# A change to a kernel

A Trainium2 kernel in raw Bass. Each change is traced through the code before it is run; then its result is given, and at the end why.

## The inputs

From the reference program:

~~~python
D_MODEL = 1024
BATCH = 1
SEQ = 512
DEPTH = 2
N_BRANCHES = 4
BRANCH_WIDTH = D_MODEL // 4
HEAD_DIM = 64
N_HEADS = BRANCH_WIDTH // HEAD_DIM
HGRN_CHUNK = 64
IDX_HEADS = 8
IDX_DIM = 32
TOPK_MAX = 256
Q_BLOCK = 128
ROPE_THETA = 10000.0
RWKV_W_LORA = 32
RWKV_A_LORA = 32
RWKV_V_LORA = 32
RWKV_G_LORA = 64
RWKV_COLS = 3 * BRANCH_WIDTH + RWKV_W_LORA + RWKV_A_LORA + RWKV_G_LORA
D_FF = 4 * D_MODEL
NORM_EPS = 1e-6
RWKV_GN_EPS = 64e-5
MASK_VALUE = -1e30
COL_SIZES = (
    BRANCH_WIDTH, BRANCH_WIDTH, BRANCH_WIDTH, BRANCH_WIDTH,
    BRANCH_WIDTH, BRANCH_WIDTH, BRANCH_WIDTH,
    IDX_HEADS * IDX_DIM, IDX_DIM, IDX_HEADS,
    RWKV_COLS,
    BRANCH_WIDTH, BRANCH_WIDTH, BRANCH_WIDTH, N_HEADS,
    N_BRANCHES * D_MODEL,
)
IN_COLS = sum(COL_SIZES)
kernel_name = 'hybrid_gated_hgrn2_dsa_rwkv7_fox'
F32 = jnp.float32
_drawn_inputs = setup_inputs
def setup_inputs(seed: int = 0) -> dict:
    key = jax.random.key(seed)
    ks = jax.random.split(key, 32)
    W = BRANCH_WIDTH
    def nrm(k, shape, scale):
        return scale * jax.random.normal(k, shape, F32)
    def gain(k, n):
        return 1.0 + nrm(k, (DEPTH, n), 0.02)
    return {
        'x': nrm(ks[0], (BATCH, SEQ, D_MODEL), 1.0),
        'norm_mix_pre': gain(ks[1], D_MODEL),
        'norm_mix_post': gain(ks[2], D_MODEL),
        'norm_mlp_pre': gain(ks[3], D_MODEL),
        'norm_mlp_post': gain(ks[4], D_MODEL),
        'w_in': nrm(ks[5], (DEPTH, D_MODEL, IN_COLS), D_MODEL ** -0.5),
        'w_branch': nrm(ks[6], (DEPTH, N_BRANCHES, W, D_MODEL), W ** -0.5),
        'w_out': nrm(ks[7], (DEPTH, D_MODEL, D_MODEL), D_MODEL ** -0.5),
        'hgrn_lb_logits': nrm(ks[8], (DEPTH, W), 1.0),
        'hgrn_norm_w': gain(ks[9], HEAD_DIM),
        'fox_f_bias': 2.0 + nrm(ks[10], (DEPTH, N_HEADS), 0.5),
        'rwkv_mu': jax.random.uniform(ks[11], (DEPTH, RWKV_COLS), F32),
        'rwkv_w0': -3.0 + nrm(ks[12], (DEPTH, W), 1.0),
        'rwkv_w2': nrm(ks[13], (DEPTH, RWKV_W_LORA, W), 0.5 * RWKV_W_LORA ** -0.5),
        'rwkv_a0': nrm(ks[14], (DEPTH, W), 0.5),
        'rwkv_a2': nrm(ks[15], (DEPTH, RWKV_A_LORA, W), RWKV_A_LORA ** -0.5),
        'rwkv_g2': nrm(ks[16], (DEPTH, RWKV_G_LORA, W), RWKV_G_LORA ** -0.5),
        'rwkv_k_k': 0.85 + nrm(ks[17], (DEPTH, W), 0.05),
        'rwkv_k_a': 1.0 + nrm(ks[18], (DEPTH, W), 0.05),
        'rwkv_r_k': nrm(ks[19], (DEPTH, N_HEADS, HEAD_DIM), 0.1),
        'rwkv_ln_w': gain(ks[20], W),
        'rwkv_ln_b': nrm(ks[21], (DEPTH, W), 0.02),
        'rwkv_v0': nrm(ks[22], (DEPTH - 1, W), 0.5),
        'rwkv_v1': nrm(ks[23], (DEPTH - 1, W, RWKV_V_LORA), W ** -0.5),
        'rwkv_v2': nrm(ks[24], (DEPTH - 1, RWKV_V_LORA, W), RWKV_V_LORA ** -0.5),
        'w_up': nrm(ks[25], (DEPTH, D_MODEL, D_FF), D_MODEL ** -0.5),
        'w_down': nrm(ks[26], (DEPTH, D_FF, D_MODEL), D_FF ** -0.5),
    }
def setup_inputs(seed=0):
    import zlib
    import numpy as np
    out = dict(_drawn_inputs(seed))
    spreads = {}
    factors = {'norm_mlp_pre': 2.72,
     'norm_mlp_post': 2.907,
     'hgrn_norm_w': 13.517,
     'rwkv_ln_w': 19.107,
     'rwkv_ln_b': 18.539,
     'norm_mix_post': 2.749,
     'fox_f_bias': 5.521,
     'rwkv_r_k': 4.058}
    for name, (base, spread) in spreads.items():
        noise = np.random.default_rng([zlib.crc32(name.encode()), seed]).standard_normal(out[name].shape)
        drawn = base * np.exp(spread * noise) if base else spread * noise
        out[name] = jnp.asarray(drawn.astype(out[name].dtype))
    for name, factor in factors.items():
        out[name] = (out[name] * factor).astype(out[name].dtype)
    return out
~~~

## The kernel

This version passes the check below. Parts that the changes do not touch are left out, as marked.

~~~python
import numpy as np
import concourse.bass as bass
from concourse import mybir
from contextlib import ExitStack
LAYERS, T, D = 2, 512, 1024
P = 128
KT = D // P
W = D // 4
HD = 64
H = W // HD
NT = T // P
FT = W // P
IH, IDIM, TOPK = 8, 32, min(256, T // 4)
DFF = 4 * D
QUARTERS = 4
EPS, GN_EPS = 1e-6, 64e-5
# ... lines 17 to 54 left out
def schedule():
    reach, taken, gated = {}, {}, {}
    at = 0
    def place(key, steps, limit):
        nonlocal at
        at = max(at, min(at + steps, END[INDEX[limit]]))
# ... lines 61 to 64 left out
        at = max(at, end)
# ... lines 66 to 85 left out
    all_of("C", ("cl", 0))
# ... lines 87 to 98 left out
    all_of("D", ("dv", 1))
# ... lines 100 to 108 left out
        "b_att": (1, 1), "c_start": 8, "c_prep": (4, 4, 4, 20), "c_mask": 3, "c_level": (1, 1), "c_out": (2, 2, 2), "c_norm": 4,
        "d_prep": 4, "d_att": (2, 2)}
REACH, TAKEN_TO, GATED_TO = schedule()
PC, _n = {}, 0
for name, n in (("pre", 8), ("post", 8), ("mpre", 8), ("mpost", 8), ("hgw", 1), ("lb0", 2), ("lb1", 2),
                ("foxb", 1), ("mu", 7), ("w0", 2), ("a0", 2), ("kk", 2), ("ka", 2), ("rk", 2), ("lnw", 2),
                ("lnb", 2), ("v0", 2), ("flag", 1)):
    PC[name] = _n
    _n += n
NPAR = _n
# ... lines 119 to 125 stand in the diff
LEVELS = [2 ** i for i in range(7)]
def constants():
    c = np.zeros((P, NCON), np.float32)
    i, j = np.arange(P)[:, None], np.arange(P)[None, :]
    put = lambda name, v: c.__setitem__((slice(None), slice(CC[name], CC[name] + v.shape[1])), v)
    put("ident", (i == j) * 1.0)
    put("ones", np.ones((P, P)))
    put("blk", (i // HD == j // HD) * 1.0)
    def rot(dim):
        half, r = dim // 2, j % dim
        return np.where((r < half) & (i == j + half), -1.0, 0.0) + np.where((r >= half) & (i == j - half), 1.0, 0.0)
    put("roth", rot(HD))
    put("roti", rot(IDIM))
    put("rep", (i == j % IDIM) * 1.0)
    put("reprot", (rot(IDIM)[:, :IDIM])[:, np.arange(P) % IDIM])
    put("cneg", np.where(j > i, NEG, 0.0))
    put("slt", (i < j) * 1.0)
    put("sle", (i <= j) * 1.0)
    put("sgt", (i > j) * 1.0)
    sel = np.zeros((P, H))
    for h in range(H):
# ... lines 147 to 152 stand in the diff
        same = i // (2 * n) == j // (2 * n)
        m[:, 0, k] = same & (i % (2 * n) < n) & (j % (2 * n) >= n)
        m[:, 1, k] = m[:, 0, k].T
    rope = np.zeros((P, 4, T), np.float32)
    for k, dim in enumerate((HD, IDIM)):
        inv = (1.0 / (np.float32(10000.0) ** (np.arange(0, dim, 2, dtype=np.float32) / np.float32(dim)))).astype(np.float32)
        ang = np.arange(T, dtype=np.float32)[None, :] * inv[:, None]
        rope[:, 2 * k] = np.tile(np.cos(ang), (2 * P // dim, 1))
        rope[:, 2 * k + 1] = np.tile(np.sin(ang), (2 * P // dim, 1))
    return c, m.reshape(P, -1), rope.reshape(P, -1)
# ... lines 163 to 165 left out
    def at(self, layer, k):
        return self.handle, layer * self.per_layer + k
    def up(self, times=1):
        self.count += times
        return self.handle, 1
def trunk_kernel(nc, x_in, wproj, wmerge, wrest, par_in, con_in, mask_in, rope_in, out):
# ... lines 172 to 174 left out
    MUL, ADD, SUB = ALU.mult, ALU.add, ALU.subtract
    ctx = ExitStack()
    with ctx:
# ... lines 178 to 180 left out
        def signal(name, per_layer):
            signals.append(Signal(ctx.enter_context(nc.semaphore(name)), name, per_layer))
            return signals[-1]
        x = sb("x", [P, KT, T])
        hn = [sb(f"hn_{n}", [P, KT, T], f32r) for n in ("hi", "lo")]
        y = [sb(f"y_{n}", [P, 2, FT, T], f32r) for n in ("hi", "lo")]
# ... lines 187 to 189 left out
        slab = sb("slab", [P, 20, FT * T])
        assert nc.sbuf_base == slab0 + 20 * FT * T * 4
        acc = slab[:, 16:20, :].rearrange("p a (t n) -> p (a t) n", n=T)
        mix = slab[:, 0:4, :].rearrange("p a (t n) -> p (a t) n", n=T)
        u = [nc.alloc_sbuf_tensor_at(f"u_{n}", [P, KT, T], f32r, offset=slab0 + (8 + 4 * i) * FT * T * 4)
# ... lines 195 to 198 left out
        tmp = sb("tmp", [P, 4, T])
        rstd = sb("rstd", [P, T])
        small = sb("small", [P, T])
# ... lines 202 to 205 left out
        v1st = sb("v1st", [P, FT, T])
        ps = [ctx.enter_context(nc.psum_tensor(f"bank{i}", [P, 512], f32)) for i in range(8)]
        def S(i, half=None):
            v = slab[:, i, :].rearrange("p (t n) -> p t n", t=FT)
            return v if half is None else v[:, half, :]
        def C(name, lo=0, hi=P, n=P):
            return con[lo:hi, CC[name]:CC[name] + n]
# ... lines 213 to 229 left out
        def half(i):
            return slab[:, i // 2, (i % 2) * T:(i % 2 + 1) * T]
# ... lines 232 to 239 left out
        cleared = ctx.enter_context(nc.semaphore("buffers_cleared"))
        carrier = ctx.enter_context(nc.semaphore("wait_carrier"))
        stored = ctx.enter_context(nc.semaphore("out_stored"))
        rope_in_ = signal("rope_loaded", 16)
        w_arrived = [ctx.enter_context(nc.semaphore(f"weights_arrived_{s}")) for s in range(2)]
        par_loaded = signal("params_loaded", 16)
        x_tiles = signal("x_updated", 2 * KT)
        X0 = KT + 1
        dense_done = signal("dense_done", MLP0 + 16 * QUARTERS)
        w_hi_done = signal("weights_hi_ready", CHUNKS)
        w_split = signal("weights_split", CHUNKS)
        act_took = signal("act_took_dense", ACT0 + 8 * QUARTERS)
        dve_took = signal("dve_took_dense", DVE0 + 8 * QUARTERS)
        dve_step = signal("dve_step", 245)
# ... lines 254 to 260 stand in the diff
        a_prep = signal("a_gate_logit_ready", 1)
        a_ln = signal("a_log_gate_ready", 1)
        a_diff = signal("a_decay_exponents_ready", 8)
        a_exp = signal("a_decays_ready", 9)
        a_ops = signal("a_level_operands_ready", 9)
        a_sc = signal("a_scores_ready", 8 * NT)
        a_sc_used = signal("a_scores_taken", 8 * NT)
        a_tr = signal("a_keys_transposed", 4)
        a_tr_used = signal("a_keys_taken", 4)
        a_o = signal("a_outputs_ready", NT)
        a_o_used = signal("a_outputs_taken", NT)
        a_su = signal("a_state_update_ready", NT)
# ... lines 273 to 280 stand in the diff
        b_iwt = signal("b_index_weights_transposed", 1)
        b_rot = signal("b_rotated", 7)
        b_rep = signal("b_index_key_replicated", 1)
        b_rope = signal("b_rope_done", 7)
        b_ix = signal("b_index_scores_ready", IH * 3)
        b_relu = signal("b_relu_done", IH * 3)
        b_acc = signal("b_index_scores_used", IH * 3)
        b_iwc = signal("b_index_weights_copied", 1)
        at_lg = signal("logits_ready", 32)
        at_mx = signal("logits_masked", 32)
# ... lines 291 to 313 left out
        c_kkr = signal("c_key_rnorm_ready", 1)
# ... lines 315 to 325 left out
        c_xxu = signal("c_level_inverse_taken", 11 * NT)
        c_b = signal("c_rhs_ready", NT)
        c_bu = signal("c_rhs_taken", NT)
        c_u = signal("c_solution_ready", NT)
        c_uu = signal("c_solution_taken", NT)
        c_y = signal("c_outputs_ready", NT)
        c_yu = signal("c_outputs_taken", NT)
        c_s = signal("c_state_update_ready", NT)
        c_st = signal("c_state_ready", NT + 1)
        c_mean = signal("c_mean_ready", 2)
# ... lines 336 to 343 stand in the diff
        y_hi = signal("attention_hi_ready", 2 * NT)
        acc0 = signal("acc_cleared", 1)
        u_ready = signal("hidden_ready", 4 + 8 * QUARTERS)
        block = ctx.enter_context(nc.Block())
        ONCE = 16 * 2
        @block.sync
        def _(sp):
            sp.dma_start(con[:, :], con_in).then_inc(once, 16)
            NM = 2 * len(LEVELS) * P
            sp.dma_start(slab[:, 0:2, :].rearrange("p a n -> p (a n)")[:, 0:NM], mask_in).then_inc(once, 16)
# ... lines 354 to 369 left out
        def _(pe):
# ... lines 371 to 373 left out
            with pe.Fori(0, LAYERS) as L:
# ... lines 375 to 420 left out
                def norm_sum(j, m):
                    pe.wait_ge(*squared.at(L, j * KT + m + 1))
                    mm(ps[4][:, :], C("ones"), tmp[:, m % 2, :], start=m == 0, stop=m == KT - 1).then_inc(*sumsq.up())
# ... lines 424 to 426 left out
                def attention(which, q, k, v, pt):
                    base = 16 * which
                    def logits(i):
# ... lines 430 to 437 left out
                        if not last:
                            ins = mm(ps[4 + i % 2][:, b * P:n], C("ident"), C("cneg"), start=False, stop=True)
# ... lines 440 to 453 left out
                    for i in range(16):
# ... lines 455 to 460 left out
                        for j in range(i // H + 1):
                            ins = pe.transpose(ps[6][:, j * P:(j + 1) * P], S(6 + i % 4 // 2, i % 2)[:, j * P:(j + 1) * P],
                                               C("ident"))
# ... lines 464 to 492 left out
                for c in range(NT):
# ... lines 494 to 497 left out
                    for t in range(FT):
                        ins = pe.transpose(ps[4][:, t * P:(t + 1) * P], S(5)[:, t, c * P:(c + 1) * P], C("ident"))
                    ins.then_inc(*a_tr.up())
                    dense(("a_keys", c + 1))
                AT = [slab[:, 16 + c // 2, (c % 2) * T:(c % 2 + 1) * T] for c in range(NT)]
# ... lines 503 to 524 left out
                for t in range(FT):
                    mm(ps[4 + t][:, :], C("blk"), S(19, t), start=True, stop=True).then_inc(*a_ss.up())
# ... lines 527 to 530 left out
                for tt in range(NT):
                    ins = pe.transpose(ps[7][:, tt * P:(tt + 1) * P], small[:, tt * P:(tt + 1) * P], C("ident"))
                ins.then_inc(*b_iwt.up())
                for r, (src, t, con_name) in enumerate(((8, 0, "roth"), (8, 1, "roth"), (9, 0, "roth"), (9, 1, "roth"),
# ... lines 535 to 537 left out
                    mm(ps[4 + r % 2][:, :], C(con_name), S(src, t), start=True, stop=True).then_inc(*b_rot.up())
                    dense(("b_rope", r))
                mm(ps[6][:, :], C("rep", 0, IDIM), small[0:IDIM, :], start=True, stop=True).then_inc(*b_rep.up())
                pe.wait_ge(*b_rope.at(L, 5))
                mm(ps[4][:, :], C("reprot", 0, IDIM), small[0:IDIM, :], start=True, stop=True).then_inc(*b_rot.up())
# ... lines 543 to 558 left out
                dense("C")
# ... lines 560 to 579 left out
                for t in range(FT):
                    pe.wait_ge(*c_sq.at(L, t + 1))
                    mm(ps[6 + t][:, :], C("blk"), S(5, t), start=True, stop=True).then_inc(*c_ss.up())
                dense(("c_prep", 2))
                for t in range(FT):
                    pe.wait_ge(*c_vgs.at(L, 2))
                    pe.wait_ge(*c_sq.at(L, 3 + t))
                    mm(ps[4 + t][:, :], C("blk"), S(0, t), start=True, stop=True).then_inc(*c_ss.up())
# ... lines 588 to 590 left out
                for src in (8, 5, 14):
                    for half in range(2):
                        if n_tr >= 4:
                            pe.wait_ge(*c_tru.at(L, n_tr - 3))
                        for cc in range(2):
                            for t in range(FT):
                                ins = pe.transpose(ps[4 + n_tr % 4][:, cc * 256 + t * P:cc * 256 + (t + 1) * P],
                                                   S(src)[:, t, (2 * half + cc) * P:(2 * half + cc + 1) * P], C("ident"))
# ... lines 599 to 677 left out
                for t in range(FT):
                    mm(ps[4 + t][:, :], C("blk"), S(3, t), start=True, stop=True).then_inc(*c_mean.up())
                dense(("c_norm", 0))
                for t in range(FT):
# ... lines 682 to 684 left out
                    mm(ps[6 + t][:, :], C("blk"), S(5, t), start=True, stop=True).then_inc(*c_var.up())
# ... lines 686 to 690 left out
                dense("D")
# ... lines 692 to 694 left out
                for h in range(H):
                    mm(ps[4 + h][:, :], con[SM_F:SM_F + H, CC["sel"] + h:CC["sel"] + h + 1].to_broadcast([H, P]),
# ... lines 697 to 725 left out
        def _(act):
            fn = act.activation
            def link(ins, sig=act_step):
                ins.then_inc(*sig.up())
                act.wait_ge(*sig.at(L, sig.count))
# ... lines 731 to 733 left out
            with act.Fori(0, LAYERS) as L:
                def hi_part(c):
                    act.wait_ge(w_arrived[c % 2], L * (8 * CHUNKS) + 16 * (c // 2 + 1))
                    if c >= 2:
                        act.wait_ge(*dense_done.at(L, LAST_OF_CHUNK[c - 2] + 1))
                    size = CHM if DENSE[LAST_OF_CHUNK[c]][0].startswith("branch") else CH
                    fn(wsp[0][:, c % 2, 0:size], wsl[:, c % 2, 0:size], ACT.Copy).then_inc(*w_hi_done.up())
                def copy(o_, scale=1.0):
                    return lambda b_: fn(o_, b_, ACT.Copy, scale=scale)
# ... lines 743 to 745 left out
                def forget(i):
                    def go(b_):
                        fn(S(2, i), b_, ACT.Sigmoid)
                        return fn(S(1, i), b_, ACT.Sigmoid, scale=-1.0)
# ... lines 750 to 762 left out
                def take(place_):
                    while place[0] < MLP0:
# ... lines 765 to 782 left out
                            ins = fn(mix[:, i, :], b_, ACT.Copy)
                        else:
                            ins = to_sbuf[name](i)(b_)
                        ins.then_inc(*act_took.up())
                        if gate:
                            act.wait_ge(*dense_done.at(L, d + 2))
                        if CHUNK_OF[d] + 2 < MLP_CHUNK0:
                            hi_part(CHUNK_OF[d] + 2)
                        place[0] = d + 1 + gate
                def norm_hi(j):
# ... lines 793 to 802 stand in the diff
                        b = i // H
                        act.wait_ge(*at_tr.at(L, base + i + 1))
                        fn(S(pt + i % 4 // 2, i % 2)[:, 0:(b + 1) * P], ps[6][:, 0:(b + 1) * P], ACT.Copy)\
                            .then_inc(*at_pt.up())
                        take(("bd"[which] + "_att", i, 1))
                    for i in range(16):
                        b, h = divmod(i, H)
                        n = (b + 1) * P
                        buf = S(6 + i % 4 // 2, i % 2)
                        act.wait_ge(*at_mx.at(L, base + i + 1))
                        fn(buf[:, 0:n], buf[:, 0:n], ACT.Exp, scale=-1.0, bias=col[:, 1, i % 4:i % 4 + 1],
# ... lines 814 to 821 left out
                    act.wait_ge(*at_pv.at(L, which * NT + b + 1))
                    if b == 0 and which:
                        act.wait_ge(*dense_done.at(L, INDEX[("branch1", KT - 1)] + 1))
                    fn(y[0][:, 1, :, b * P:(b + 1) * P], ps[7][:, b % 2 * 256:b % 2 * 256 + 256].rearrange("p (t n) -> p t n", t=FT),
                       ACT.Copy).then_inc(*y_hi.up())
                for m in range(KT):
                    act.wait_ge(*x_tiles.at(L, m + 2))
                    if m >= 2:
                        act.wait_ge(*sumsq.at(L, m - 1))
                    fn(tmp[:, m % 2, :], x[:, m, :], ACT.Square).then_inc(*squared.up())
# ... lines 832 to 841 stand in the diff
                act.wait_ge(*a_prep.at(L, 1))
                fn(S(2), S(2), ACT.Ln).then_inc(*a_ln.up())
                E = slab[:, 5, :]
                take(("a_level", 0))
                for lv in range(1, 8):
                    act.wait_ge(*a_diff.at(L, lv))
                    fn(E, E, ACT.Exp).then_inc(*a_exp.up())
                    take(("a_level", lv))
                act.wait_ge(*a_diff.at(L, 8))
                fn(slab[:, 6, :], slab[:, 2, :], ACT.Exp).then_inc(*a_exp.up())
                fn(slab[:, 5, :], slab[:, 5, :], ACT.Exp).then_inc(*a_exp.up())
                kh_ = slab[:, 7, :].rearrange("p (c n) -> p c n", c=NT)
                for c in range(NT):
                    act.wait_ge(*a_tr.at(L, c + 1))
                    fn(kh_[:, c, :], ps[4][:, 0:256], ACT.Copy).then_inc(*a_tr_used.up())
                    take(("a_keys", c + 1))
                for c in range(NT):
                    act.wait_ge(*a_o.at(L, c + 1))
                    fn(S(18)[:, :, c * P:(c + 1) * P], ps[5][:, 0:256].rearrange("p (t n) -> p t n", t=FT), ACT.Copy)\
                        .then_inc(*a_o_used.up())
                    take(("a_chunk", c))
                act.wait_ge(*a_o_used.at(L, NT))
# ... lines 864 to 872 stand in the diff
                rope_in_.count += 16
                take(("b_rope", 0))
                act.wait_ge(*b_iwt.at(L, 1))
                fn(iw[:, :, :], ps[7][:, :].rearrange("p (t n) -> p t n", t=NT)[:, :, SM_IW:SM_IW + IH], ACT.Copy,
                   scale=1.0 / 16.0).then_inc(*b_iwc.up())
                for r in range(1, 7):
                    take(("b_rope", r))
                n_ix = 0
                for b in range(1, NT):
# ... lines 882 to 891 left out
                take("C")
# ... lines 893 to 895 left out
                for i_ in range(4):
                    t = i_ % 2
                    act.wait_ge(*c_lw.at(L, i_ + 1))
                    if i_ < 2:
                        ins = fn(S(2, t), ps[4 + i_ % 4][:, :], ACT.Sigmoid, bias=pcol("w0", t))
                    else:
                        ins = fn(S(3, t), ps[4 + i_ % 4][:, :], ACT.Sigmoid, bias=pcol("a0", t))
                    ins.then_inc(*c_sg.up())
                take(("c_prep", 0))
                act.wait_ge(*c_vh.at(L, 1))
                fn(S(11, 0)[0:32, :], ps[6][0:32, :], ACT.Copy).then_inc(*c_vhc.up())
                take(("c_prep", 1))
                for t in range(FT):
                    act.wait_ge(*c_vg.at(L, t + 1))
# ... lines 910 to 917 stand in the diff
                fn(slab[:, 7, :], slab[:, 2, :], ACT.Exp)
                fn(col[:, 3, :], col[:, 4, :], ACT.Exp).then_inc(*c_exd.up())
                take(("c_prep", 3))
                tmf = [slab[:, i, :] for i in (1, 2, 4)]
                for n_tr in range(6):
                    act.wait_ge(*c_tr.at(L, n_tr + 1))
                    fn(tmf[n_tr // 2][:, (n_tr % 2) * T:(n_tr % 2 + 1) * T], ps[4 + n_tr % 4][:, :], ACT.Copy)\
                        .then_inc(*c_tru.up())
                X_, XT_, R_ = c_halves[4:7]
# ... lines 927 to 940 left out
                    act.wait_ge(*c_u.at(L, c + 1))
                    fn(R_[:, 256:512], ps[5][:, 0:256], ACT.Copy).then_inc(*c_uu.up())
                    take(("c_out", c, 1))
                    act.wait_ge(*c_y.at(L, c + 1))
                    fn(S(3)[:, :, c * P:(c + 1) * P], ps[6][:, 0:256].rearrange("p (t n) -> p t n", t=FT), ACT.Copy)\
                        .then_inc(*c_yu.up())
                    take(("c_out", c, 2))
                take(("c_norm", 0))
                act.wait_ge(*c_cen.at(L, 1))
# ... lines 950 to 958 stand in the diff
                link(fn(s5, s5, ACT.Exp, scale=-1.0))
                fn(s5, s5, ACT.Ln, bias=C("ones", SM_F, SM_F + H, 1)).then_inc(*d_ln.up())
                take(("d_prep", 0))
                for h in range(H):
                    act.wait_ge(*d_bc.at(L, h + 1))
                    fn(S(14 + h // 2, h % 2), ps[4 + h][:, :], ACT.Copy).then_inc(*d_bcu.up())
# ... lines 965 to 977 stand in the diff
                        c = MLP_CHUNK0 + j
                        act.wait_ge(w_arrived[c % 2], L * (8 * CHUNKS) + q * 128 + 16 * (c // 2 + 1))
                        act.wait_ge(*dense_done.at(L, q * 16 + (MLP0 + j - 1)))
                        fn(wsp[0][:, j % 2, 0:CH], wsl[:, j % 2, 0:CH], ACT.Copy).then_inc(*w_hi_done.up(QUARTERS))
                        if 2 <= j < 10:
                            m = j - 2
                            act.wait_ge(*u_ready.at(L, q * KT + m + 1))
                            fn(tmp[:, m % 4, :], ps[m % 4][:, :], ACT.Relu).then_inc(*act_took.up(QUARTERS))
                for m in range(KT):
                    act.wait_ge(*dve_took.at(L, DVE0 + 8 * 3 + m + 1))
# ... lines 988 to 994 stand in the diff
            pool.wait_ge(once, ONCE)
            pool.sem_inc(w_split.handle, 2)
            with pool.Fori(0, LAYERS) as L:
                def carry_wait():
                    pool.sem_inc(carrier, 1)
                def lo_part(c):
                    pool.wait_ge(*w_hi_done.at(L, c + 1))
                    size = CHM if DENSE[LAST_OF_CHUNK[c]][0].startswith("branch") else CH
                    raw, (hi, lo) = wsl[:, c % 2, 0:size], (w[:, c % 2, 0:size] for w in wsp)
                    pool.tensor_tensor(lo, raw, hi.bitcast(f32), SUB).then_inc(*w_split.up())
                for c in range(MLP_CHUNK0):
                    lo_part(c)
                    for d in range(MLP0):
                        if DENSE[d][0].startswith("branch") and CHUNK_OF[d] == c - 2:
# ... lines 1009 to 1014 left out
                            else:
                                pool.tensor_tensor(acc[:, m, :], acc[:, m, :], tmp[:, 2 + i_ % 2, :], ADD)\
# ... lines 1017 to 1029 left out
        def _(dve):
            tt, ts, stt = dve.tensor_tensor, dve.tensor_scalar, dve.scalar_tensor_tensor
            def link(ins, sig=dve_step):
                ins.then_inc(*sig.up())
                dve.wait_ge(*sig.at(L, sig.count))
            dve.wait_ge(once, ONCE)
            dve.wait_ge(x_loaded, 16)
            dve.wait_ge(cleared, 1)
            NM = 2 * len(LEVELS) * P
            dve.tensor_copy(msk[:, :], slab[:, 0:2, :].rearrange("p a n -> p (a n)")[:, 0:NM]).then_inc(masks_ready, 1)
            dve.wait_ge(masks_ready, 1)
            dve.sem_inc(x_tiles.handle, X0)
            with dve.Fori(0, LAYERS) as L:
# ... lines 1043 to 1049 stand in the diff
                            dve.wait_ge(*h_ready.at(L, n_ - 1))
                        stt(tmp[:, 2 + m % 2, :], x[:, m, :], pcol(gain, m), rstd[:, :], MUL, MUL).then_inc(*h_raw.up())
                        if m:
                            norm_lo(n_ - 1)
                    norm_lo(n_)
                def norm_lo(n_):
                    m = n_ % KT
# ... lines 1057 to 1063 stand in the diff
                        tt(x[:, m, :], x[:, m, :], src[:, m, :], ADD).then_inc(*x_tiles.up())
                    for m in range(KT):
                        stt(src[:, m, :], src[:, m, :], pcol(gain, m), rstd[:, :], MUL, MUL).then_inc(*dve_step.up())
                        if m:
                            add(m - 1)
                    add(KT - 1)
                def split(src, hi, lo, sig):
                    link(dve.tensor_copy(hi, src))
                    tt(lo, src, hi.bitcast(f32), SUB).then_inc(*sig.up())
                place = [0]
# ... lines 1074 to 1099 left out
                link(tt(col[:, 5, 2:4], col[:, 7, 0:2], col[:, 7, 2:4], ADD))
                link(dve.reciprocal(col[:, 5, 4:6], col[:, 5, 2:4]))
                link(stt(lb[:, 0, :], col[:, 7, 2:4], pcol("flag"), col[:, 5, 4:6], MUL, MUL))
                link(ts(lb[:, 1, :], lb[:, 0, :], -1.0, 1.0, MUL, ADD))
                dve.wait_ge(*act_took.at(L, TAKEN_BY["act"][INDEX[("ag", 1)]]))
                for t in range(FT):
                    ins = ts(S(1, t), S(1, t), lb[:, 1, t:t + 1], None, MUL)
                ins.then_inc(*a_ops.up())
                for t in range(FT):
                    ins = ts(S(2, t), S(2, t), lb[:, 1, t:t + 1], lb[:, 0, t:t + 1], MUL, ADD)
                link(ins)
                ts(slab[:, 2, :], slab[:, 2, :], 2.0 ** -63, None, ALU.max).then_inc(*a_prep.up())
# ... lines 1112 to 1114 left out
                for t in range(FT):
                    carry_wait()
                    link(dve.tensor_tensor_scan(S(2, t), con[:, CC["seg"]:CC["seg"] + T], S(2, t), 0.0, MUL, ADD))
                b_, E, q_, k_ = (slab[:, i, :] for i in (2, 5, 0, 1))
                AT = [slab[:, 16 + c // 2, (c % 2) * T:(c % 2 + 1) * T] for c in range(NT)]
                def exponents(n):
                    bb, ee = blocks(b_, n), blocks(E, n)
                    nb = FT * T // (2 * n)
# ... lines 1123 to 1125 left out
                for lv in range(8):
                    if lv < 7:
                        n = LEVELS[lv]
                    for c in range(NT):
                        dve.wait_ge(*a_sc.at(L, lv * NT + c + 1))
                        if lv == 0:
                            tt(heads(AT[c]), heads(ps[4 + c][:, :]), over_heads(C("ident")), MUL).then_inc(*a_sc_used.up())
# ... lines 1133 to 1144 left out
                bc = b_.rearrange("p (b n) -> p b n", n=P)
                tt(slab[:, 5, :].rearrange("p (b n) -> p b n", n=P), bc[:, :, P - 1:P].to_broadcast([P, FT * NT, P]), bc, SUB)\
                    .then_inc(*a_diff.up())
                dve.wait_ge(*a_exp.at(L, 9))
                link(dve.tensor_copy(col[:, 3, :], slab[:, 6, :].rearrange("p (b n) -> p b n", n=P)[:, :, P - 1]))
                tt(slab[:, 6, :], slab[:, 6, :], q_, MUL)
                tt(slab[:, 5, :], slab[:, 5, :], k_, MUL).then_inc(*a_ops.up())
                for c in range(NT):
                    dve.wait_ge(*a_su.at(L, c + 1))
                    for t in range(FT):
# ... lines 1155 to 1165 stand in the diff
                gated("B")
                dve.wait_ge(*act_took.at(L, TAKEN_BY["act"][INDEX[("bv", 1)]]))
                dve.wait_ge(*rope_in_.at(L, 16))
                r_ = 0
                for src, cs in ((S(8), 0), (S(9), 0), (S(11), 1)):
                    for t in range(FT):
                        dve.wait_ge(*b_rot.at(L, r_ + 1))
                        link(tt(S(2, 0), ps[4 + r_ % 2][:, :], S(cs, 1), MUL))
                        link(tt(src[:, t, :], src[:, t, :], S(cs, 0), MUL))
                        link(tt(src[:, t, :], src[:, t, :], S(2, 0), ADD), b_rope)
# ... lines 1176 to 1181 left out
                link(tt(S(2, 1), S(2, 1), S(2, 0), ADD), b_rope)
# ... lines 1183 to 1186 left out
                for b in range(1, NT):
                    n = (b + 1) * P
                    sc = scores(b)
                    for j in range(IH):
                        dve.wait_ge(*b_relu.at(L, n_ix + 1))
                        r9 = S(3, n_ix % 2)[:, 0:n]
                        if j == 0:
                            ins = ts(sc, r9, iw[:, b, j:j + 1], None, MUL)
                        else:
                            ins = stt(sc, r9, iw[:, b, j:j + 1], sc, MUL, ADD)
# ... lines 1197 to 1199 left out
                    link(tt(sc[:, b * P:n], sc[:, b * P:n], C("cneg"), ADD))
# ... lines 1201 to 1214 left out
                for b in range(1, NT):
                    n = (b + 1) * P
                    sc = scores(b)
                    ins = ts(sc, sc, -2e38, NEG, ALU.is_gt, MUL)
                link(ins)
                def softmax(which, bias):
# ... lines 1221 to 1226 left out
                    def probs(i):
# ... lines 1228 to 1230 left out
                        link(dve.reciprocal(col[:, 6, i % 4:i % 4 + 1], col[:, 2, i % 4:i % 4 + 1]))
                        ts(buf, buf, col[:, 6, i % 4:i % 4 + 1], None, MUL).then_inc(*at_p.up())
                    for i in range(16):
# ... lines 1234 to 1240 left out
                        dve.tensor_tensor_reduce(out=buf, in0=ps[4 + i % 2][:, 0:n], in1=bias(b, h, n), scale=-HD ** -0.5,
                                                 scalar=3e38, op0=ADD, op1=ALU.min, accum_out=col[:, 1, i % 4:i % 4 + 1])\
# ... lines 1243 to 1251 left out
                softmax(0, lambda b, h, n: C("cneg") if b == 0 else scores(b))
                gated("C")
                dve.wait_ge(*act_took.at(L, TAKEN_BY["act"][INDEX[("cl", 0)]]))
                for i, (s_, n_) in ((3, (15, 1)), (1, (13, 2)), (2, (14, 2)), (0, (12, 2))):
                    src = S(s_)[:, 0:n_, :]
                    dd = S(0)[:, 0:n_, :]
                    tt(dd[:, :, 1:T], src[:, :, 0:T - 1], src[:, :, 1:T], SUB)
                    link(ts(dd[:, :, 0:1], src[:, :, 0:1], -1.0, None, MUL))
                    for t in range(n_):
                        ins = stt(src[:, t, :], dd[:, t, :], pcol("mu", 2 * i + t), src[:, t, :], MUL, ADD)
                    link(ins, c_mix if i in (3, 2) else dve_step)
                for t in range(FT):
                    ins = ts(S(4, t), S(13, t), pcol("kk", t), None, MUL)
# ... lines 1265 to 1269 left out
                link(ts(slab[:, 2, :], slab[:, 2, :], -float(np.exp(-0.5)), None, MUL))
                for t in range(FT):
                    carry_wait()
                    link(dve.tensor_tensor_scan(S(1, t), con[:, CC["seg"]:CC["seg"] + T], S(2, t), 0.0, MUL, ADD))
                link(ts(slab[:, 0, :], slab[:, 3, :], -1.0, None, ADD))
                for t in range(FT):
                    ins = ts(S(0, t), S(0, t), pcol("ka", t), 1.0, MUL, ADD)
# ... lines 1277 to 1284 left out
                link(tt(slab[:, 14, :], slab[:, 14, :], slab[:, 7, :], ADD))
                dve.tensor_copy(v1st[:, :, :].rearrange("p t n -> p (t n)"), slab[:, 14, :])
                dve.wait_ge(*c_ss.at(L, 2))
                for t in range(FT):
                    ins = ts(S(5, t), ps[6 + t][:, :], 1e-24, None, ALU.max)
# ... lines 1290 to 1294 left out
                fac4 = col[:, 4, :].rearrange("p (t c) -> p t c", t=FT)
                dve.tensor_copy(mid, cc[:, :, P // 2 - 1])
                link(dve.tensor_copy(end, cc[:, :, P - 1]))
                link(tt(cc, cc, mid[:, :, None].to_broadcast([P, FT * NT, P]), SUB))
                tt(slab[:, 2, :], slab[:, 1, :], slab[:, 2, :], SUB)
                link(tt(col[:, 4, :], end, mid, SUB))
                link(tt(fac4[:, :, 0:NT - 1], fac4[:, :, 0:NT - 1], mid4[:, :, 1:NT], ADD), c_ex)
                gated(("c_prep", 2))
                dve.wait_ge(*c_ss.at(L, 4))
# ... lines 1304 to 1309 stand in the diff
                tt(slab[:, 6, :], slab[:, 6, :], slab[:, 12, :], MUL)
                stt(slab[:, 7, :], slab[:, 7, :], -1.0, slab[:, 4, :], MUL, MUL)
                link(tt(slab[:, 5, :], slab[:, 8, :], slab[:, 3, :], MUL))
                link(tt(slab[:, 8, :], slab[:, 8, :], slab[:, 13, :], MUL), c_til)
                link(dve.memset(st[:, :, :], 0.0), c_st)
                gated(("c_prep", 3))
                LTm, MTm, RBm, RKm, X_, XT_, R_, *PPs = c_halves
                dve.wait_ge(*c_tru.at(L, 6))
                link(dve.tensor_copy(heads(PPs[1]), over_heads(C("ident"))))
                for c in range(NT):
# ... lines 1320 to 1323 left out
                    dve.tensor_copy(heads(X_), over_heads(C("ident")))
                    link(dve.tensor_copy(heads(XT_), over_heads(C("ident"))))
                    for i in range(6):
                        dve.wait_ge(*c_m.at(L, 6 * c + i + 1))
                        if i < 4:
                            pair = c_pairs[i // 2].rearrange("p (m t two n) -> p m t two n", m=2, two=2, n=P)
                            mask = C("slt" if i < 2 else "sle")[:, None, None, :].to_broadcast([P, 2, FT, P])
# ... lines 1331 to 1341 left out
                    for lv in range(1, 7):
# ... lines 1343 to 1348 left out
                        link(dve.tensor_copy(heads(PPs[(lv + 1) % 2]), over_heads(C("ident"))))
                        gated(("c_level", c, lv, 1))
                    gated(("c_out", c, 1))
                    dve.wait_ge(*c_s.at(L, c + 1))
                    for t in range(FT):
                        ins = tt(st[:, t, :], st[:, t, :], ps[7][:, t * HD:(t + 1) * HD], ADD)
                    link(ins)
                    for t in range(FT):
                        ins = ts(st[:, t, :], st[:, t, :], col[:, 3, t * NT + c:t * NT + c + 1], None, MUL)
                    link(ins, c_st)
                    gated(("c_out", c, 2))
                dve.wait_ge(*c_mean.at(L, 2))
# ... lines 1361 to 1371 stand in the diff
                link(ins)
                link(tt(slab[:, 3, :], slab[:, 3, :], slab[:, 0, :], ADD))
                dve.wait_ge(*c_g.at(L, 2))
                for t in range(FT):
                    ins = tt(S(3, t), ps[4 + t][:, :], S(3, t), MUL)
                link(ins)
                gated("D")
                dve.wait_ge(*dense_done.at(L, INDEX[("branch0", KT - 1)] + 1))
                split(S(3), y[0][:, 0, :, :], y[1][:, 0, :, :], y_ready)
                f_, t5, c5 = small[SM_F:SM_F + H, :], S(13, 0)[SM_F:SM_F + H, :], S(13, 1)[SM_F:SM_F + H, :]
                link(ts(f_, f_, pcol("foxb", 0, SM_F, SM_F + H), None, ADD))
                stt(t5, f_, -1.0, f_, MUL, ALU.max).then_inc(*d_abs.up())
                link(ts(f_, f_, 0.0, None, ALU.min))
# ... lines 1385 to 1387 left out
                dve.tensor_tensor_scan(c5, C("ones", SM_F, SM_F + H, P)[:, 0:1].to_broadcast([H, T]), t5, 0.0, MUL, ADD)\
# ... lines 1389 to 1399 left out
                with dve.Fori(0, QUARTERS) as q:
                    for m in range(KT):
                        r_ = tmp[:, m % 4, :]
                        dve.wait_ge(*act_took.at(L, q * KT + (ACT0 + m + 1)))
                        def chained(ins, sig=dve_step):
                            per_quarter = 8 * 2 if sig is dve_step else 8
# ... lines 1406 to 1411 left out
                    for m in range(KT):
                        dve.wait_ge(*dense_done.at(L, q * 16 + (MLP0 + 8 + m + 1)))
                        tt(acc[:, m, :], acc[:, m, :], ps[m % 4][:, :], ADD).then_inc(*dve_took.up(QUARTERS))
                dve_step.count += 3 * 16
# ... lines 1416 to 1418 left out
def pack_weights(inputs):
    w_in, w_branch = np.asarray(inputs["w_in"]), np.asarray(inputs["w_branch"])
    w_out, w_up, w_down = (np.asarray(inputs[n]) for n in ("w_out", "w_up", "w_down"))
# ... lines 1422 to 1424 left out
    for l in range(LAYERS):
        wl = w_in[l]
        small = np.zeros((D, P), np.float32)
# ... lines 1428 to 1434 left out
        for n in range(4):
            for i in range(KT):
                cs = slice(P * i, P * (i + 1))
                merge.append(np.concatenate([chunk(wl[:, GATE + n * D:][:, cs]), chunk(w_branch[l, n][:, cs])], axis=1))
        rest += [chunk(w_out[l][:, P * i:P * (i + 1)]) for i in range(KT)]
        for q in range(QUARTERS):
            rest += [chunk(w_up[l][:, D * q + P * i:D * q + P * (i + 1)]) for i in range(KT)]
            rest += [chunk(w_down[l][D * q:D * (q + 1), P * i:P * (i + 1)]) for i in range(KT)]
    return np.stack(proj), np.stack(merge), np.stack(rest)
def pack_params(inputs):
    par = np.zeros((LAYERS, P, PAR), np.float32)
    a = {k: np.asarray(v) for k, v in inputs.items()}
    for l in range(LAYERS):
        g = max(l - 1, 0)
        def put(name, v):
            v = v.reshape(-1, P).T
            par[l, :, PC[name]:PC[name] + v.shape[1]] = v
        for name, key in (("pre", "norm_mix_pre"), ("post", "norm_mix_post"), ("mpre", "norm_mlp_pre"),
# ... lines 1453 to 1455 left out
            put(name, a[key][l])
        put("v0", a["rwkv_v0"][g])
        put("hgw", np.concatenate([a["hgrn_norm_w"][l]] * 2))
        put("lb0", a["hgrn_lb_logits"][0])
        put("lb1", a["hgrn_lb_logits"][1])
# ... lines 1461 to 1468 left out
def kernel(**inputs):
# ... lines 1470 to 1474 left out
    x = np.asarray(inputs["x"])[0].T.reshape(KT, P, T).transpose(1, 0, 2).reshape(P, KT * T)
    arrays = {"x_in": x, "wproj": proj, "wmerge": merge, "wrest": rest, "params": pack_params(inputs),
              "tables": con, "masks": msk, "rope": rope}
    arrays = {k: np.ascontiguousarray(v) for k, v in arrays.items()}
    args = [nc.dram_tensor(k, v.shape, mybir.dt.from_np(v.dtype), kind="ExternalInput").ap() for k, v in arrays.items()]
    args.append(nc.dram_tensor("out", (P, KT * T), mybir.dt.float32, kind="ExternalOutput").ap())
# ... lines 1481 to 1483 left out
    return got.reshape(P, KT, T).transpose(1, 0, 2).reshape(D, T).T.reshape(1, T, D)
~~~

## The check

Each version is built for the chip and then run in the instruction-level simulator with its race detector on. The run must end, and the outputs must be finite and agree with the reference within bounds. A version can fail by a data race, a semaphore race, a deadlock, NaN or inf, wrong values, a read of memory that it has not written, or a refusal by the build. The simulator fills memory that was never written with NaN and refuses most reads of bytes that still belong to an earlier tile.

## Change 1, to the kernel above

~~~diff
--- before.py
+++ after.py
@@ -119,7 +119,7 @@
 PAR = NPAR + 256 + 64 + 256
 CC, _n = {}, 0
 for name, n in (("ident", P), ("ones", P), ("blk", P), ("roth", P), ("roti", P), ("rep", P), ("reprot", P),
-                ("cneg", P), ("slt", P), ("sle", P), ("sgt", P), ("sel", H), ("seg", T), ("eps", 1)):
+                ("cneg", P), ("slt", P), ("sle", P), ("sgt", P), ("sel", H), ("seg", T), ("eps", 1), ("gneps", 1)):
     CC[name] = _n
     _n += n
 NCON = _n
@@ -147,6 +147,7 @@
         sel[SM_F + h, h] = 8.0
     put("sel", sel)
     put("eps", np.full((P, 1), EPS))
+    put("gneps", np.full((P, 1), GN_EPS))
     put("seg", np.broadcast_to((np.arange(T) % P != 0) * 1.0, (P, T)))
     m = np.zeros((P, 2, len(LEVELS), P), np.float32)
     for k, n in enumerate(LEVELS):
@@ -254,7 +255,7 @@
         act_step = signal("act_step", 8)
         squared = signal("squared", 4 * KT)
         sumsq = signal("sum_of_squares", 4 * KT)
-        rstd_done = signal("rstd_by_exp", 4)
+        std_ready = signal("deviation_ready", 4)
         h_raw = signal("h_ready", 2 * KT)
         h_hi = signal("h_hi_ready", 2 * KT)
         h_ready = signal("h_split", 2 * KT)
@@ -273,8 +274,7 @@
         a_st = signal("a_state_ready", NT + 1)
         a_sq = signal("a_squared", 2)
         a_ss = signal("a_sum_ready", 2)
-        a_var = signal("a_var_ready", 1)
-        a_r = signal("a_rstd_ready", 1)
+        a_r = signal("a_deviation_ready", 2)
         y_ready = signal("y_ready", 2)
         lb_in = signal("bound_logits_ready", 1)
         lb_exp = signal("bound_exps_ready", 1)
@@ -336,8 +336,7 @@
         c_cen = signal("c_centred", 1)
         c_csq = signal("c_centred_squared", 2)
         c_var = signal("c_variance_sum_ready", 2)
-        c_vv = signal("c_variance_ready", 1)
-        c_rr = signal("c_rstd_ready", 1)
+        c_rr = signal("c_deviation_ready", 2)
         merged = signal("merged_ready", 4 * KT)
         product = dve_took
         m_split = signal("merged_split", KT)
@@ -793,10 +792,11 @@
                     for m in range(KT):
                         act.wait_ge(*h_raw.at(L, j * KT + m + 1))
                         fn(hn[0][:, m, :], tmp[:, 2 + m % 2, :], ACT.Copy).then_inc(*h_hi.up())
-                def norm_rstd(j):
+                        if j == 0 and m == 2:
+                            hi_part(1)
+                def norm_std(j):
                     act.wait_ge(*sumsq.at(L, (j + 1) * KT))
-                    link(fn(rstd[:, :], ps[4][:, :], ACT.Ln, scale=1.0 / D, bias=C("eps", n=1)))
-                    fn(rstd[:, :], rstd[:, :], ACT.Exp, scale=-0.5).then_inc(*rstd_done.up())
+                    fn(rstd[:, :], ps[4][:, :], ACT.Sqrt, scale=1.0 / D, bias=C("eps", n=1)).then_inc(*std_ready.up())
                 def attention(which, pt):
                     base = 16 * which
                     def transposed(i):
@@ -832,10 +832,9 @@
                 act.wait_ge(*x_tiles.at(L, X0))
                 act.dma_start(par[:, :], par_in[bass.ds(L, 1)].rearrange("a p n -> (a p) n")).then_inc(par_loaded.handle, 16)
                 par_loaded.count += 16
-                norm_rstd(0)
+                norm_std(0)
                 hi_part(0)
                 norm_hi(0)
-                hi_part(1)
                 act.wait_ge(*lb_in.at(L, 1))
                 fn(col[:, 7, 0:4], col[:, 6, 0:4], ACT.Exp).then_inc(*lb_exp.up())
                 take("A")
@@ -864,9 +863,9 @@
                 for t in range(FT):
                     fn(S(19, t), S(18, t), ACT.Square).then_inc(*a_sq.up())
                 take(("a_norm", 0))
-                act.wait_ge(*a_var.at(L, 1))
-                link(fn(slab[:, 0, :], slab[:, 0, :], ACT.Ln))
-                fn(slab[:, 0, :], slab[:, 0, :], ACT.Exp, scale=-0.5).then_inc(*a_r.up())
+                for t in range(FT):
+                    act.wait_ge(*a_ss.at(L, t + 1))
+                    fn(S(0, t), ps[4 + t][:, :], ACT.Sqrt, scale=1.0 / HD, bias=C("eps", n=1)).then_inc(*a_r.up())
                 take("B")
                 act.wait_ge(*y_ready.at(L, 1))
                 act.dma_start(slab[:, 0:2, :].rearrange("p a n -> p (a n)"), rope_in).then_inc(rope_in_.handle, 16)
@@ -910,8 +909,7 @@
                     fn(S(6, t), ps[4 + t][:, :], ACT.Sigmoid, bias=pcol("v0", t)).then_inc(*c_vgs.up())
                 take(("c_prep", 2))
                 act.wait_ge(*c_kkv.at(L, 1))
-                link(fn(slab[:, 5, :], slab[:, 5, :], ACT.Ln))
-                fn(slab[:, 5, :], slab[:, 5, :], ACT.Exp, scale=-0.5).then_inc(*c_kkr.up())
+                fn(slab[:, 5, :], slab[:, 5, :], ACT.Sqrt).then_inc(*c_kkr.up())
                 act.wait_ge(*c_ex.at(L, 1))
                 fn(slab[:, 6, :], slab[:, 1, :], ACT.Exp)
                 fn(slab[:, 8, :], slab[:, 1, :], ACT.Exp, scale=-1.0)
@@ -950,9 +948,9 @@
                 for t in range(FT):
                     fn(S(5, t), S(3, t), ACT.Square).then_inc(*c_csq.up())
                 take(("c_norm", 1))
-                act.wait_ge(*c_vv.at(L, 1))
-                link(fn(slab[:, 5, :], slab[:, 5, :], ACT.Ln))
-                fn(slab[:, 5, :], slab[:, 5, :], ACT.Exp, scale=-0.5).then_inc(*c_rr.up())
+                for t in range(FT):
+                    act.wait_ge(*c_var.at(L, t + 1))
+                    fn(S(5, t), ps[6 + t][:, :], ACT.Sqrt, scale=1.0 / HD, bias=C("gneps", n=1)).then_inc(*c_rr.up())
                 take("D")
                 act.wait_ge(*d_abs.at(L, 1))
                 s5 = S(13, 0)[SM_F:SM_F + H, :]
@@ -965,13 +963,13 @@
                 take(("d_prep", 1))
                 attention(1, 8)
                 take("rest")
-                norm_rstd(1)
+                norm_std(1)
                 for m in range(KT):
                     act.wait_ge(*x_tiles.at(L, X0 + m + 1))
                     if m >= 2:
                         act.wait_ge(*sumsq.at(L, 2 * KT + m - 1))
                     fn(tmp[:, m % 2, :], x[:, m, :], ACT.Square).then_inc(*squared.up())
-                norm_rstd(2)
+                norm_std(2)
                 norm_hi(1)
                 with act.Fori(0, QUARTERS) as q:
                     for j in range(16):
@@ -988,7 +986,7 @@
                     if m >= 2:
                         act.wait_ge(*sumsq.at(L, 3 * KT + m - 1))
                     fn(tmp[:, m % 2, :], acc[:, m, :], ACT.Square).then_inc(*squared.up())
-                norm_rstd(3)
+                norm_std(3)
         @block.gpsimd
         def _(pool):
             pool.memset(v1st[:, :, :], 0.0).then_inc(cleared, 1)
@@ -1043,7 +1041,8 @@
                 def carry_wait():
                     dve.sem_inc(carrier, 1)
                 def norm_h(j, gain):
-                    dve.wait_ge(*rstd_done.at(L, j + 1))
+                    dve.wait_ge(*std_ready.at(L, j + 1))
+                    link(dve.reciprocal(rstd[:, :], rstd[:, :]))
                     for m in range(KT):
                         n_ = j // 2 * KT + m
                         if m >= 2:
@@ -1057,7 +1056,8 @@
                     dve.wait_ge(*h_hi.at(L, n_ + 1))
                     tt(hn[1][:, m, :], tmp[:, 2 + m % 2, :], hn[0][:, m, :].bitcast(f32), SUB).then_inc(*h_ready.up())
                 def residual(j, src, gain):
-                    dve.wait_ge(*rstd_done.at(L, j + 1))
+                    dve.wait_ge(*std_ready.at(L, j + 1))
+                    link(dve.reciprocal(rstd[:, :], rstd[:, :]))
                     base = dve_step.count
                     def add(m):
                         dve.wait_ge(*dve_step.at(L, base + m + 1))
@@ -1155,11 +1155,8 @@
                         ins = stt(st[:, t, :], st[:, t, :], col[:, 3, t * NT + c:t * NT + c + 1],
                                   ps[6][:, t * HD:(t + 1) * HD], MUL, ADD)
                     link(ins, a_st)
-                dve.wait_ge(*a_ss.at(L, 2))
-                for t in range(FT):
-                    ins = ts(S(0, t), ps[4 + t][:, :], 1.0 / HD, EPS, MUL, ADD)
-                ins.then_inc(*a_var.up())
-                dve.wait_ge(*a_r.at(L, 1))
+                dve.wait_ge(*a_r.at(L, 2))
+                link(dve.reciprocal(slab[:, 0, :], slab[:, 0, :]))
                 link(tt(slab[:, 18, :], slab[:, 18, :], slab[:, 0, :], MUL))
                 link(stt(slab[:, 18, :], slab[:, 18, :], pcol("hgw"), slab[:, 3, :], MUL, MUL))
                 split(S(18), y[0][:, 0, :, :], y[1][:, 0, :, :], y_ready)
@@ -1304,6 +1301,7 @@
                 for t in range(FT):
                     tt(S(0, t), ps[4 + t][:, :], S(14, t), MUL)
                 dve.wait_ge(*c_kkr.at(L, 1))
+                link(dve.reciprocal(slab[:, 5, :], slab[:, 5, :]))
                 dve.wait_ge(*c_exd.at(L, 1))
                 link(tt(slab[:, 4, :], slab[:, 4, :], slab[:, 5, :], MUL))
                 link(tt(slab[:, 3, :], slab[:, 3, :], slab[:, 4, :], MUL))
@@ -1361,11 +1359,8 @@
                 for t in range(FT):
                     ins = stt(S(3, t), ps[4 + t][:, :], -1.0 / HD, S(3, t), MUL, ADD)
                 link(ins, c_cen)
-                dve.wait_ge(*c_var.at(L, 2))
-                for t in range(FT):
-                    ins = ts(S(5, t), ps[6 + t][:, :], 1.0 / HD, GN_EPS, MUL, ADD)
-                ins.then_inc(*c_vv.up())
-                dve.wait_ge(*c_rr.at(L, 1))
+                dve.wait_ge(*c_rr.at(L, 2))
+                link(dve.reciprocal(slab[:, 5, :], slab[:, 5, :]))
                 link(tt(slab[:, 3, :], slab[:, 3, :], slab[:, 5, :], MUL))
                 for t in range(FT):
                     ins = ts(S(3, t), S(3, t), pcol("lnw", t), pcol("lnb", t), MUL, ADD)
~~~

### Trace

1. Hunks in order.
 - `CC` gains `("gneps", 1)`, so `NCON` grows by one column (4 bytes per partition), and `put("gneps", ...)` fills it.
 - `rstd_done` (4) becomes `std_ready` (4). `act_step = signal("act_step", 8)` stands as an unchanged context line.
 - `a_var` goes and `a_r` becomes 2. `c_vv` goes and `c_rr` becomes 2.
 - `norm_hi` calls `hi_part(1)` after m == 2 when j == 0. The standalone `hi_part(1)` goes.
 - `norm_rstd` becomes `norm_std`: one Sqrt from `ps[4]` to `rstd`, with no `link`. It has four call sites.
 - A-norm: ACT reads `ps[4]` and `ps[5]` into `S(0, t)` by Sqrt, and DVE takes the reciprocal of `slab[:, 0, :]`.
 - C key norm: Sqrt in place on `slab[:, 5, :]`, then a DVE reciprocal.
 - C group norm: ACT reads `ps[6]` and `ps[7]` into `S(5, t)`, then a DVE reciprocal.
 - `norm_h` and `residual` each gain `link(dve.reciprocal(rstd, rstd))`.

2. Constant column. `CC["gneps"]` is assigned by the same loop that sets `NCON`, and `put` writes all 128 rows. The whole of `con` comes in by `sp.dma_start(con[:, :], con_in)`. `C("gneps", n=1)` is a [128, 1] fp32 SBUF bias, a form that the Trainium skill gives for ACTIVATE. Growth is 4 bytes, so no space sum is needed. The name is written before it is read.

3. `hi_part(1)` moved. Does `lo_part(1)` or the dense work lose order? `w_hi_done` is still raised first for chunk 0 and then for chunk 1, on one engine. For c = 1 the only wait is `w_arrived[1]` at `L*8*CHUNKS + 16`. At m == 2 ACT has raised `h_hi` three times, so DVE can go on to `h_raw` for m = 3 and m = 4 without needing chunk 1. No printed cycle arises.

4. `rstd` handoff. ACT's Sqrt carries `std_ready.up()`. DVE waits for j + 1, takes the reciprocal and links. The next ACT write of `rstd` waits for `sumsq` of a later norm. For j = 2, those sums come from x tiles updated in `residual(1)`, whose `add` waits for each `stt` that reads `rstd`; the last sum needs the last `add`. That write-after-read order is present.

5. A-norm. Is `S(0, t)` free for ACT? It held `q_`, last read by DVE before the ninth `a_ops`, ahead of the state and output work. ACT now waits `a_ss` 1 and 2, raised by `mm(ps[4 + t], ..., S(19, t))`. Those sums follow the squares of the outputs. DVE waits `a_r` 2, which covers both halves; the dropped `a_ss` wait on DVE is implied, because each Sqrt waited for its own sum. The two `a_r` increments match the declared 2. The reads of `ps[4]` and `ps[5]` are on ACT only here. The banks' next user is `b_rot`, whose waits are partly left out.

6. C norms. The key norm input is clamped by `1e-24, ALU.max`, so the root is at least about 1e-12 and its reciprocal is finite. `slab[:, 5, :]` passes DVE, ACT, DVE under `c_kkv`, then `c_kkr`, then the link. In the group norm, `S(5, t)` was read by the matmul that raises `c_var` t + 1, and ACT writes it after that wait. `c_rr` rises twice, as declared. No shortage of order shows.

7. Removed and added links, counted against the declared steps. The rule is `at`: `return self.handle, layer * self.per_layer + k`, with k from the Python `count`. Each `up()` must therefore total `per_layer` per layer.
 - `act_step` before: `norm_rstd` at 0, 1, 2, 3 gives 4; A-norm, C key norm and C group norm give 3; `link(fn(s5, s5, ACT.Exp, scale=-1.0))` gives 1. The sum is 8, exactly the constant, so no omitted line adds any.
 - `act_step` after: only the `s5` link remains. The sum is 1 against a declared 8.

8. Does a changed line set the 8 again? The context line keeps `signal("act_step", 8)`. At L = 0 the wait is for 1 and the semaphore is 1, so it passes. At L = 1 the wait is for 8 + 1 = 9 while the semaphore reaches 2. No printed increment supplies the other seven. ACT would stop there in layer 1.

9. `dve_step`, declared `signal("dve_step", 245)` and outside every hunk. Reciprocals added: `norm_h` twice (j = 0, 2), `residual` twice (j = 1, 3), A-norm, C key norm and C group norm, seven in all. The removed `ts` pairs raised `a_var` and `c_vv`, not `dve_step`. Seven more per layer gives 252 against 245. At L = 1 the first link in `norm_h` waits for 246 or a little above, which layer 0's surplus already meets. The first `stt` would then read `rstd` with nothing to show that the reciprocal had finished. The Trainium skill's VectorE page says the DRAIN does not make a same-engine read-after-write safe, so this is a real hazard too.

10. Which is met first? `signal()` appends each `Signal` to the `signals` list together with its name, and `count` is advanced by hand for sums that Fori hides (`dve_step.count += 3 * 16`, `up(QUARTERS)`) and for the 16 that the `par` DMA adds (`par_loaded.count += 16`). That bookkeeping makes `count` equal `per_layer` at the end of the trace, even where no later `at` uses it. The lines after the last quarter loop are left out, so the comparison itself is not seen. The printed lines do show the invariant broken for two signals: 1 against 8 and 252 against 245.

11. Weighing. The dataflow of the new Sqrt and reciprocal pairs closes. The certain fault is the two stale per-layer totals. If the totals are compared while the kernel is built, which the `signals` list with names and the manual count corrections point to, the build stops there. If not, layer 1 runs with early DVE waits and then with ACT stuck at 9. A pass is excluded by the counts either way. The forecast is a refusal at build, with the layer 1 race or hang as the alternative.

Verdict before the run: the build refuses it (chance of passing: 3 in 100).

### Result

The version failed with a data race.

~~~text
RaceCondition: Single-core race (core 0)
READ(rstd) without proper synchronization with prior op WRITE(rstd) which is DVE instruction #789, but this READ is only synchronized with DVE instructions through #788.
Prior Instruction I-11566 : DVE Reciprocal wait:S[deviation_ready]>=R[DVE_tmp_11563] out=[dt.float32@rstd_set:[[512, 128], [1, 512]]] in=[dt.float32@rstd_set:[[512, 128], [1, 512]]]  update:S[dve_step]++1
Current Instruction I-11572 : DVE TensorScalarPtr wait:S[dve_step]>=R[DVE_tmp_11569] out=[dt.float32@tmp_set+1024:[[2048, 128], [1, 512]]] in=[dt.float32@x_set:[[4096, 128], [1, 512]], dt.float32@par_set:[[638, 128], [1, 1]], dt.float32@rstd_set:[[512, 128], [1, 512]]] op0=AluOpType.mult reverse0=False op1=AluOpType.mult reverse1=False apply_transpose=False is_tensor_scalar_addr=False is_scalar_tensor_tensor=True is_tensor_tensor_scan=False negate_second_output=False  update:S[h_ready]++1
~~~

## Trying a fix

Step 9 found this fault. Its seven linked reciprocals raise `dve_step` 252 times a layer against the declared 245, so in layer 1 the wait before `TensorScalarPtr` I-11572 passes without `Reciprocal` I-11566, DVE #789. Both totals need correcting, since step 8's stale `act_step` 8 would stop ACT.

~~~diff
--- before.py
+++ after.py
@@ -252,6 +252,6 @@
         act_took = signal("act_took_dense", ACT0 + 8 * QUARTERS)
         dve_took = signal("dve_took_dense", DVE0 + 8 * QUARTERS)
-        dve_step = signal("dve_step", 245)
-        act_step = signal("act_step", 8)
+        dve_step = signal("dve_step", 252)
+        act_step = signal("act_step", 1)
         squared = signal("squared", 4 * KT)
         sumsq = signal("sum_of_squares", 4 * KT)
~~~

With 252, each layer 1 wait on `dve_step` asks for the exact increment of its own instruction, the reciprocal of `rstd` included. With 1, the surviving `s5` link waits for 2 in layer 1, which ACT reaches. The counts rest on 245 and 8 having been exact before the change. What remains is a hidden order fault at a bank whose next user stands in left-out lines; the printed waits make that unlikely. Chance of passing: 90 in 100.

The patched version passed the check.

The run confirms the two totals together: the check passes with 252 and 1, though the patched version was not run on a chip. No run tested the `act_step` hunk alone, so it rests on the count. The patch cures the fault, adds no wait and gives up no part of the change. The cause puts the fault "in layer 1"; the arithmetic supports that, but the message prints no layer.

## Why change 1 failed

The deciding rule is the code's own: `at` returns `layer * self.per_layer + k`, so the declared total must equal the increments per layer. Before the change the totals matched, so each `link` waited in both layers for the increment of its own instruction.

On the chip, the VectorE page says DRAIN does not make a same-engine read-after-write safe. Its measured cases between two VectorE instructions are a [P, 1] statistic from `tensor_reduce` read as a scalar and a tile tail, so whether this full-row pair returns stale values is unsettled. The same early waits in layer 1 uncover a pair close to the measured scalar case: `link(dve.reciprocal(col[:, 6, ...` followed by the `ts` that takes it as scalar. Stale scalars are to be expected there. This was not run on a chip.

The trace in hindsight. Step 9 reached the cause. Its "real hazard too" claims more for this pair on the chip than the page's measured cases settle. Step 10 then went wrong. From "appends each `Signal` to the `signals` list" and `dve_step.count += 3 * 16` it inferred a comparison at build time, which step 11 ranked first. No printed line makes that comparison, and the failing version reached the race detector. The corrections to `count` serve the later `at` calls in the same layer or keep the totals right; neither purpose shows a refusal. On printed lines alone, step 11 should have ranked the race first: `norm_h(0)` opens layer 1, well before ACT's surviving link on `s5`.

Step 8's second fault holds by the code: ACT would hang at that link in layer 1. No run showed it, since the race came earlier, and the patched version removes it together with the first fault. The counts in step 7 (8 before, 1 after) and step 9 (seven added DVE links) are right.

To carry over. When a change adds or removes increments of a semaphore whose wait values are `layer * per_layer + k`, recount its increments per layer against the declared total: too small a total lets second-layer waits pass early, too large a total can make them wait for increments that never come. For such a total, rank a build refusal first only where a printed line makes the check.
